# A change to a kernel

A Trainium2 kernel in raw Bass. Each change is traced through the code before it is run; then its result is given, and at the end why.

## The inputs

From the reference program:

~~~python
D_MODEL = 1024
BATCH = 1
SEQ = 1024
DEPTH = 1
DEC_BATCH = 8
DEC_SEQ = 1
PAST_LEN = 256
PAGE_SIZE = 128
N_HEADS = 8
HEAD_DIM = 64
V_DIM = 2 * HEAD_DIM
QK_WIDTH = N_HEADS * 2 * HEAD_DIM
ATTN_WIDTH = N_HEADS * V_DIM
ROPE_THETA = 10000.0
Q_BLOCK = 128
POOL_WINDOWS = (2, 4, 8, 16)
POOL_GROUPS = len(POOL_WINDOWS)
POOL_GROUP_DIM = 128
POOL_WIDTH = POOL_GROUPS * POOL_GROUP_DIM
POOL_OUT_DIM = D_MODEL // POOL_GROUPS
POOL_BUF = max(POOL_WINDOWS) - 1
N_BRANCHES = 2
IN_COLS = 2 * QK_WIDTH + ATTN_WIDTH + POOL_WIDTH + N_BRANCHES * D_MODEL
N_GROUPS = 4
EXPERTS_PER_GROUP = 4
N_EXPERTS = N_GROUPS * EXPERTS_PER_GROUP
TOP_K_IN_GROUP = 2
EXPERT_FF = D_MODEL // 4
LN_EPS = 1e-5
SUBLN_EPS = 1e-5
N_MOD = 6
kernel_name = "hybrid_pool_diffattn_hmoe_decode_step"
~~~

The reference program's inputs, by name, type and shape:

~~~text
x_prompt: float32 [1, 1024, 1024]
x_sample: float32 [8, 1, 1024]
cache_k: float32 [1, 20, 128, 8, 2, 64]
cache_v: float32 [1, 20, 128, 8, 128]
state_pool: float32 [1, 8, 15, 512]
page_table: int32 [8, 2]
c_prompt: float32 [1, 1024]
c_sample: float32 [8, 1024]
w_ada: float32 [1, 1024, 6144]
b_ada: float32 [1, 6144]
w_in: float32 [1, 1024, 5632]
lambda_q1: float32 [1, 64]
lambda_k1: float32 [1, 64]
lambda_q2: float32 [1, 64]
lambda_k2: float32 [1, 64]
subln_g: float32 [1, 128]
w_pool: float32 [1, 4, 128, 256]
pool_scale: float32 [1, 1024]
w_out: float32 [1, 1024, 1024]
ln1_g: float32 [1, 1024]
ln1_b: float32 [1, 1024]
w_group: float32 [1, 1024, 4]
b_group: float32 [1, 4]
w_router: float32 [1, 1024, 16]
b_router: float32 [1, 16]
w_e_gate: float32 [1, 16, 1024, 256]
w_e_up: float32 [1, 16, 1024, 256]
w_e_down: float32 [1, 16, 256, 1024]
ln2_g: float32 [1, 1024]
ln2_b: float32 [1, 1024]
~~~

## The kernel

This version passes the check below. Parts that the changes do not touch are left out, as marked.

~~~python
from contextlib import ExitStack
import numpy as np
import concourse.bass as bass
from concourse import mybir
F32 = mybir.dt.float32
F32R = mybir.dt.float32r
BF16 = mybir.dt.bfloat16
I32 = mybir.dt.int32
U32 = mybir.dt.uint32
ALU = mybir.AluOpType
ACT = mybir.ActivationFunctionType
AX = mybir.AxisListType
P = 128
D = 1024
KC = D // P
SEQ = 1024
NS = 8
T = SEQ + NS
PIECE = T // 3
NT = SEQ // P
# ... lines 21 to 81 left out
    def __init__(self, sem, per, first=0):
        self.sem, self.per, self.first = sem, per, first
    def wait(self, eng, h, k):
        eng.wait_ge(self.sem, h * self.per + (self.first + k + 1))
    def wait_first(self, eng, k):
        eng.wait_ge(self.sem, k + 1)
class Again:
    def __init__(self, sem, last):
        self.sem, self.last = sem, last
    def wait(self, eng, value):
        eng.wait_ge(self.sem, self.last + value)
class Chain:
    def __init__(self, eng, sem):
        self.eng, self.sem, self.base, self.n = eng, sem, 0, 0
# ... lines 96 to 118 left out
def _build(nc, ctx, I, O):
    def sb(name, shape, dt):
        return ctx.enter_context(nc.sbuf_tensor(name, shape, dt))
    def sem(name):
        return ctx.enter_context(nc.semaphore(name))
# ... lines 124 to 148 left out
    ident, ones = const("ident"), const("ones")
# ... lines 150 to 152 left out
    OB = ctx.enter_context(nc.psum_tensor("OB", [P, 512], F32))
# ... lines 154 to 159 left out
    lamt = smp.take(4)
    sublng = smp.take(1)
    pscale = smp.take(8)
    modT = smp.take(144, 16, 9)
# ... lines 164 to 207 left out
    xr = f.take(9 * D, 9, D)
    crow = f.take(D)
    AW = 256
    modrow = [crow[:, D - AW * (b + 1):D - AW * b] for b in range(3)]
    ada_from = f.at - 3 * AW
    badab = [f.take(AW) for _ in range(3)]
    sTc = f.take(72, 8, 9)
    adaw = [f.take(KC * AW, KC, AW) for _ in range(2)]
# ... lines 216 to 221 left out
    hs32 = f.take(64, 8, 8)
    NADA = NMOD * D // AW
    EARLY = 8
    CHUNK = [0, 4, 1, 5, 2, 6, 3, 7] + list(range(EARLY, NADA))
    ABUF = [n % 3 for n in range(EARLY)] + [(n - EARLY) % 3 for n in range(EARLY, NADA)]
    LANES = 4
    LW = AW // LANES
# ... lines 229 to 233 left out
    hT = [r.take(KC * T, KC, T) for _ in range(2)]
    whl = [[r.take(KC * P, KC, P) for _ in range(2)] for _ in range(2)]
# ... lines 236 to 241 left out
    ada_row = sem("ada_row")
    ada_st = [sem(f"ada_st{i}") for i in range(3)]
    cT_done, silu_done, cT_copied = sem("cT_done"), sem("silu_done"), sem("cT_copied")
    modT_done, modT_copied = sem("modT_done"), sem("modT_copied")
    xT_done, h_hi, h_lo, hs_ready = sem("xT_done"), sem("h_hi"), sem("h_lo"), sem("hs_ready")
    h_full = sem("h_full")
    late_copied = sem("late_copied")
    lam_exp = sem("lam_exp")
    lam_sum = sem("lam_sum")
# ... lines 251 to 270 left out
    w_landed = [sem(f"w_landed{i}") for i in range(2)]
    w_hi = Event(sem("w_hi"), 5, 4)
    w_lo = Event(sem("w_lo"), 5, 4)
# ... lines 274 to 299 left out
    q32, k32, v32 = f.take(T), f.take(T), f.take(T)
    assert f.at - 3 * T >= ada_one + KC * AW // 2 - KC * P
    swp = [f.take(PIECE) for _ in range(2)]
    wraw2 = [f.take(KC * P, KC, P) for _ in range(2)]
    wraw = wraw2
    assert f_pool <= f.at - 2 * KC * P and f.at - KC * P <= NF - 1344
# ... lines 306 to 313 left out
    qhl = [r2.take(SEQ) for _ in range(2)]
    khl = [r2.take(SEQ) for _ in range(2)]
    vhl = [r2.take(SEQ, 8, P) for _ in range(2)]
# ... lines 317 to 338 left out
    mt32 = [at(a).rearrange("p (k n) -> p k n", k=KC) for a in (0, 1024, 2064)]
# ... lines 340 to 344 left out
    h2T = at(10968).rearrange("p (k n) -> p k n", k=KC)
# ... lines 346 to 349 left out
    wrgv = f.take(KC * 20, KC, 20)
    brg = f.take(20)
    rlv = f.take(180, 9, 20)
    wrg_wide = [F[:, 21240 + 20 * k:21240 + 20 * k + 32] for k in range(KC)]
    lane_sum, lane_sel = [at(7344 + P * i, P) for i in range(2)], at(7600, 20)
    lane_bank = [OB[:, 256 + P * i:256 + P * i + P] for i in range(2)]
    lanes_ready, lanes_copied = Again(pnT_ready.sem, H), Again(w8_done.sem, H)
    assert f.at <= NF - 18 * SLOT_TILES - P
    r3 = Pool_(R, NR)
    wo = [r3.take(KC * D, KC, D) for _ in range(2)]
    r3.at = 2 * KC * T
    mhl = [[r3.take(D, KC, P) for _ in range(2)] for _ in range(3)]
    WB = [AB[:, :], S[:, 0:1024], S[:, 1024:2048]]
    off3 = resum[:, 0:1]
    TABLES = 13
    def at3(n):
        t = NT if n == 0 else n - 1
        return t, NS if n == 0 else P
    wo_landed = [Again(ld_ada[i], 32 * ABUF.count(i)) for i in range(3)] + [Again(swap_landed[i], 64 * 3 * H) for i in range(2)]
    x3_landed, X3 = pool_st, 16 * 4
    off3_done, norm3_done = Again(comb.sem, 8 * H), Again(wt_hi.sem, 10 * H)
    mb_hi, mb_lo = Again(v_hi.sem, H), Again(bd_done.sem, H)
    wo_hi, wo_lo = sem("wo_hi"), sem("wo_lo")
    tab_landed = sem("tab_landed")
    m_landed = [Again(sem(f"m_landed{i}"), 0) for i in range(2)] + [Again(state_st, 16)]
# ... lines 375 to 410 left out
    r3.at = KC * 512 * 4 + 2 * D * 2
    row_hot = r3.take(18 * P, 18, P)
    r3.at = KC * 512 * 2
# ... lines 414 to 419 left out
    raw_g, raw_u = [[at(a, KC * FF).rearrange("p (k n) -> p k n", k=KC) for a in pair] for pair in ((12000, 0), (14048, 2048))]
# ... lines 421 to 427 left out
    gu = [[r4.take(KC * 512, KC, 512) for _ in range(2)] for _ in range(2)]
    dn = [[r4.take(2 * D, 2, D) for _ in range(2)] for _ in range(2)]
    hg = [[r4.take(D, KC, P) for _ in range(2)] for _ in range(2)]
# ... lines 431 to 443 left out
    f = Pool_(F, NF)
    f.at = 11264
    total5 = [f.take(1) for _ in range(3)]
    nmean5 = [f.take(1) for _ in range(3)]
    square5 = [f.take(1) for _ in range(3)]
    rstd5 = [f.take(1) for _ in range(3)]
    aident = f.take(P)
    assert f.at <= 12000
    f.at = f_tables
    g2b, l2g, l2b = [f.take(D) for _ in range(3)]
    x5_landed = [Again(ld_c, 48), Again(ld_x, 16 * 9), Again(ld_small, 16 * 8)]
    y5_landed = [Again(s_, 16 * (SLOT_TILES // 2)) for s_ in xg_landed] + [Again(sem(f"y5_landed{i}"), 0) for i in range(2, NT + 1)]
# ... lines 456 to 462 stand in the diff
    N_CHUNKS = 5 * H
    def chunk_of(s):
        if s < 3:
            return 0, s
        h, j = divmod(s - 3, 5)
        if h == H - 1:
            return h, 3 + j
        return (h + 1, j) if j < 3 else (h, j)
    def kind(g):
        h, c = chunk_of(g // 3)
        return h, 3 * c + g % 3
    def step_pieces(h, i):
# ... lines 475 to 478 left out
    PBANK = (PB, TB[1])
    UBANK = (TB[1], TB[1], TB[1], Sb[0])
    POOLBANK = (TB[0], OB)
    def late_after(n):
        return [EARLY + 2 + n + (n > 5) + (n > 8) + e for e in range(2 if n in (5, 8) else 1)]
    SQBANK = (Sb[1], Sb[3], TB[0])
    SQLAST = (Sb[2], OB, TB[0])
    LAST = 9 + 15 * (H - 1)
    def chunk_split(eng, s):
        eng.wait_ge(w_hi.sem, U_CHUNKS + s + 1)
        eng.wait_ge(w_lo.sem, U_CHUNKS + s + 1)
# ... lines 490 to 502 left out
    def _(sp):
        with nc.allow_non_contiguous_dma(reason="small tables by feature"):
# ... lines 505 to 507 left out
            def mod_store(n):
                sp.dma_start(mod_d[:, CHUNK[n] * AW:(CHUNK[n] + 1) * AW], modrow[ABUF[n]][0:9, 0:AW]).then_inc(ada_st[ABUF[n]], 16)
            def ada(n):
                b, col = ABUF[n], CHUNK[n] * AW
                if ada_turn(n) > 1:
                    sp.wait_ge(ada_row, max(m for m in range(n) if ABUF[m] == b) + 1)
                if n >= EARLY + 3:
                    mod_store(n - 3)
                sp.dma_start(adaw[b], w_ada[:, :, col:col + AW]).then_inc(ld_ada[b], 16)
                sp.dma_start(badab[b][0:9, 0:AW], I["b_ada"][:, col:col + AW].to_broadcast([9, AW])).then_inc(ld_ada[b], 16)
            ada(0)
            ada(1)
            for t in range(NT):
                sp.dma_start(xr[:, t, :], x_p[t * P:(t + 1) * P, :]).then_inc(ld_x, 16)
                if t == 3:
                    ada(2)
            sp.dma_start(xr[0:NS, NT, :], x_s).then_inc(ld_x, 16)
            for n in range(3, EARLY):
                ada(n)
            sp.dma_start(cossin, I["rope"]).then_inc(ld_small, 16)
            sp.dma_start(sublng, I["subln_g"][0].rearrange("(p o) -> p o", o=1)).then_inc(ld_small, 16)
            sp.dma_start(pscale, I["pool_scale"][0].rearrange("(k p) -> p k", p=P)).then_inc(ld_small, 16)
# ... lines 530 to 540 stand in the diff
                h, c = chunk_of(s)
                chunk_split(sp, s - 2)
# ... lines 543 to 549 stand in the diff
                w_lo.wait_first(sp, g - 2)
                wchunk(UC + g * P, g % 2)
                ada(EARLY + g + 1)
            for n in range(EARLY + 5, NADA):
                ada(n)
                if n == EARLY + 7:
                    sp.dma_start(O[7][0, :, 0:BUF - 1, :], I["state_pool"][0, :, 1:BUF, :]).then_inc(state_st, 16)
                if n == EARLY + 10:
                    chunk(0)
                if n == EARLY + 14:
                    chunk(1)
            for n in range(NADA - 3, NADA):
                sp.wait_ge(ada_row, n + 1)
# ... lines 563 to 567 left out
            def swap(g):
                h, n = kind(g)
                turn = 6 * h + n
                cols = slice((n % 3) * PIECE, (n % 3 + 1) * PIECE)
                dst, src_rows = swp[turn % 2], (q32, k32)[n // 3][:, cols]
# ... lines 573 to 699 left out
            for b in range(3):
                sp.wait_ge(ada_st[b], 16 * ABUF[EARLY:].count(b))
# ... lines 702 to 760 left out
            for t in range(NT + 1):
                out_ready.wait(sp, t + 1)
                sp.dma_start(y_p[t * P:(t + 1) * P, :] if t < NT else y_s, ya[t][0:P if t < NT else NS, :]).then_inc(out_st.sem, 16)
                if t == 2:
                    sp.dma_start(x5[NT][0:NS, :], x1_d[SEQ:T, :]).then_inc(x5_landed[2].sem, 16)
                    sp.dma_start(g2s[0:NS, :], mod_d[1:9, 5 * D:6 * D]).then_inc(tab5, 16)
            out_st.wait(sp, 16 * (NT + 1))
    @block.tensor
    def _(pe):
        mm, tr = nc.tensor.matmul, nc.tensor.transpose
        def mm3(out, w, m, start=True, stop=True):
            mm(out, w[0], m[1], start=start, stop=False)
            mm(out, w[1], m[0], start=False, stop=False)
            return mm(out, w[0], m[0], start=False, stop=stop)
        pe.wait_ge(ld_c, 48)
        pe.wait_ge(silu_done, 1)
        for k in range(KC):
            last = tr(TB[0][:, 9 * k:9 * k + 9], crow[0:9, k * P:(k + 1) * P], ident[0:9, 0:9])
        last.then_inc(cT_done, 1)
        pe.wait_ge(cT_copied, 1)
# ... lines 781 to 787 stand in the diff
            if n:
                pe.wait_ge(modT_copied, n)
            for q in range(2):
                last = tr(OB[:, 9 * q:9 * q + 9], modrow[n % 3][0:9, q * P:(q + 1) * P], ident[0:9, 0:9])
            last.then_inc(modT_done, 1)
        def x_columns(q):
            for m in range(4 * q, 4 * q + 4):
                if m == 0:
                    pe.wait_ge(ld_x, 16 * 9)
                if m >= 2:
                    pe.wait_ge(h_full, m - 1)
                for t in range(4):
                    last = tr(TB[m % 2][:, t * P:(t + 1) * P], xr[:, 4 * (m % 2) + t, (m // 2) * P:(m // 2 + 1) * P], ident)
                last.then_inc(xT_done, 1)
        for n in range(EARLY):
            if n >= 4:
                pe.wait_ge(ada_row, n - 3)
            ada(n, Sb[n % 4])
            if n >= 1:
# ... lines 807 to 812 stand in the diff
            pe.wait_ge(ld_ada[ABUF[n]], 32 * ada_turn(n))
            if n >= EARLY + 2:
                pe.wait_ge(late_copied, n - EARLY - 1)
            bank = Sb[2 + n % 2]
            for k in range(KC):
                for j in range(LANES):
                    last = mm(bank[32 * j:32 * j + 9, 0:LW], sTc[:, k, :], adaw[ABUF[n]][:, k, LW * j:LW * j + LW],
                              start=(k == 0), stop=(k == KC - 1), skip_group_check=True)
# ... lines 821 to 830 stand in the diff
            for k in range(KC):
                mm(bank[:, 0:PIECE], whl[b][0][:, k, :], x[1][:, k, :], start=(k == 0), stop=False)
                mm(bank[:, 0:PIECE], whl[b][0][:, k, :], x[0][:, k, :], start=False, stop=False)
            low()
            for k in range(KC):
                last = mm(bank[:, 0:PIECE], whl[b][1][:, k, :], x[0][:, k, :], start=False, stop=(k == KC - 1))
            return last
        def state_columns():
            pe.wait_ge(ld_pool, 16)
            for g in range(4):
                last = tr(TB[0][:, 120 * g:120 * g + 120], stt[0:120, g * P:(g + 1) * P], ident[0:120, 0:120])
            last.then_inc(stT_ready, 1)
        def turn_u(g):
# ... lines 844 to 846 left out
            tr(UBANK[g][0:BUF, 0:P], ubuf[g % 2][:, 16 + SEQ - BUF:16 + SEQ], ident)
            tr(UBANK[g][0:NS, P:2 * P], ubuf[g % 2][:, 16 + SEQ:16 + T], ident).then_inc(uT_ready, 1)
# ... lines 849 to 858 left out
        for g in range(4):
            w_hi.wait_first(pe, g)
            for s in range(3):
# ... lines 862 to 864 left out
                piece(g % 2, s, Sb[n % 2], lambda: w_lo.wait_first(pe, g)).then_inc(piece_ready.sem, 1)
# ... lines 866 to 874 left out
        def proj(g):
            if g % 3 == 0:
                pe.wait_ge(w_hi.sem, U_CHUNKS + g // 3 + 1)
            if g >= 2:
                copied(pe, g - 2)
            piece(g // 3 % 2, g % 3, PBANK[g % 2],
                  lambda: pe.wait_ge(w_lo.sem, U_CHUNKS + g // 3 + 1) if g % 3 == 0 else None).then_inc(piece_ready.sem, 1)
        def kv_rows(h, n):
# ... lines 883 to 887 left out
            bank = Sb[1 + 2 * (n % 2)]
            if n < 4:
                rows = (k32, v32)[n // 2]
                for t in range(4):
                    last = tr(bank[:, t * P:(t + 1) * P], rows[:, (4 * (n % 2) + t) * P:(4 * (n % 2) + t + 1) * P], ident)
            else:
                tr(bank[0:NS, 0:P], k32[:, SEQ:T], ident)
                last = tr(bank[0:NS, P:2 * P], v32[:, SEQ:T], ident)
            last.then_inc(kt_ready.sem, 1)
        def scores(h, i):
# ... lines 898 to 907 left out
            for a in range(0, L, 512):
                n = min(512, L - a)
                for x, y in ((0, 1), (1, 0), (0, 0)):
                    for m in range(2):
                        half = slice(HD * m, HD * m + HD)
                        mm(S[:, m * SEQ + a:m * SEQ + a + n], qhl[x][half, i * P:(i + 1) * P], khl[y][half, a:a + n],
                           start=(x == 0 and y == 1), stop=(x == 0 and y == 0), skip_group_check=True)
            for m in range(2):
                last = mm(S[:, m * SEQ + i * P:m * SEQ + L], identb[:, :], maskb[:, :], start=False, stop=True, skip_group_check=True)
            last.then_inc(s_ready.sem, 1)
        def turn(h, n):
# ... lines 919 to 934 left out
            for j in range(2):
                for t in range(2):
                    last = tr(TB[0][:, (2 * j + t) * P:(2 * j + t + 1) * P],
                              block_rows(h, 2 * p + t)[:, (2 * g + j) * P:(2 * g + j + 1) * P], ident)
            last.then_inc(t_ready.sem, 1)
        def product(h, n):
# ... lines 941 to 948 left out
            for j in range(2):
                last = mm3(OB[:, 0:256], [v[:, 2 * g + j, :] for v in vhl], [w[:, j, :] for w in wt[n % 2]],
                           start=(g == 0 and j == 0), stop=(g == p and j == 1))
            last.then_inc(pv_done.sem, 1)
        def queries(h):
            kt_copied.wait(pe, h, 4)
            bd_done.wait(pe, h, 0)
            for b in range(2):
                last = mm(Sb[1 + 2 * b], ones, Bd[:, 4 * b:4 * b + 4, :], start=True, stop=True)
            last.then_inc(qbc_ready.sem, 1)
        def squares(h):
# ... lines 960 to 967 left out
            for c in range(3):
                mm((SQBANK if h < H - 1 else SQLAST)[c][:, 0:PIECE], ones, sqr[:, c * PIECE:(c + 1) * PIECE], start=True, stop=True).then_inc(ms_ready.sem, 1)
        def page_rows(h):
            sT_done.wait(pe, h, 0)
            wt_lo.wait(pe, h, 2)
            for j in range(2):
                tr(TB[0][0:16, j * P:(j + 1) * P], sT[:, j, :], ident)
            mm(TB[0][0:16, PAST:PAST + 1], sE[:, :, :], ones[:, 0:1], start=True, stop=True).then_inc(sT_ready.sem, 1)
        def page_columns(h):
            pn_done.wait(pe, h, 0)
            wt_lo.wait(pe, h, 4)
            for j in range(2):
                tr(TB[0][:, j * 16:j * 16 + 16], ps32[0:16, j * P:(j + 1) * P], ident[0:16, 0:16])
            mm(TB[0][0:NS, 32:33], const("sel")[0:16, :], ps32[0:16, PAST:PAST + 1], start=True, stop=True).then_inc(pnT_ready.sem, 1)
        def page_values(h):
# ... lines 983 to 985 left out
            mm(TB[0][0:NS, 0:P], dgw[0:NS, :], vso, start=True, stop=False, skip_group_check=True)
# ... lines 987 to 991 left out
        def sample_columns(h):
            os_copied.wait(pe, h, 0)
            mm(TB[0][:, 0:NS], os32, const("lane"), start=True, stop=True).then_inc(osT_ready.sem, 1)
# ... lines 995 to 1115 left out
        def project(n, q, ks):
# ... lines 1117 to 1121 left out
            for k in ks:
                last = mm3(WB[b][:, 512 * q:512 * q + 512], [m[:, k, :] for m in mhl[b]],
                           [w[:, k, 512 * q:512 * q + 512] for w in wo], start=(k == 0), stop=(k == KC - 1))
            if q == 1 and ks[-1] == KC - 1:
                last.then_inc(wout_ready, 1)
        def turn_rows3(n, c, bank):
# ... lines 1128 to 1130 left out
            if bank is T0:
                pe.wait_ge(h2T_copied, 2 * n + c)
            for k in range(4 * c, 4 * c + 4):
                last = tr(bank[:, (k % 4) * P:(k % 4) * P + rows], h2t[n % 2][0:rows, k * P:(k + 1) * P], ident[0:rows, 0:rows])
            last.then_inc(h2T_ready, 1)
        def router(n):
# ... lines 1137 to 1140 left out
            for r in range(2):
                for j in range(4):
                    last = mm(lane_bank[n % 2][32 * j:32 * j + 32, 0:rows], wrg_wide[4 * r + j], h2T[:, 4 * r + j, 0:rows],
                              start=(r == 0), stop=(r == 1), skip_group_check=True)
            last.then_inc(lanes_ready.sem, 1)
        def logits(n):
            t, rows = at3(n)
            lanes_copied.wait(pe, n + 1)
            mm(OB[0:rows, 20 * t:20 * t + 20], lane_sum[n % 2][:, 0:rows], lane_sel, start=True, stop=True, skip_group_check=True).then_inc(rl_ready, 1)
# ... lines 1150 to 1174 left out
        mm(TB[1][:, 0:160], onesb[:, :], Mb[:, :], start=True, stop=True)
        mm(T0[:, 0:160], trib[:, :], Mb[:, :], start=True, stop=True).then_inc(pos_ready, 1)
        for c in range(2):
            pe.wait_ge(onehots, c + 1)
            for t in range(NT + 1):
                n, rows = 9 * c + t, P if t < NT else NS
                last = mm(OB[:, 0:SLOT_TILES], row_hot[0:rows, n, :], tile_tok[0:rows, n, :], start=(n == 0), stop=(n == 17))
        last.then_inc(idx_ready, 1)
        stage_end(pe, 1)
        def turn_rows(n, b, landed, later):
# ... lines 1185 to 1187 left out
            for k in range(KC):
                last = tr(TB[k // 4][:, (k % 4) * P:(k % 4 + 1) * P], xg[b][:, k * P:(k + 1) * P], ident)
# ... lines 1190 to 1192 left out
        def gate_up(n, b, later):
# ... lines 1194 to 1197 left out
            for q in range(2):
# ... lines 1199 to 1201 left out
                for k in range(4 * q, 4 * q + 4):
                    last = mm3(Sb[b], [x[:, k, :] for x in hg[b]], [w[:, k, :] for w in gu[b]], start=(k == 0), stop=(k == KC - 1))
            last.then_inc(gu_used, 1)
        def turn_act(n, later):
# ... lines 1206 to 1208 left out
            for c in range(2):
                last = tr(PB[:, c * P:(c + 1) * P], av[:, c * P:(c + 1) * P], ident)
# ... lines 1211 to 1223 left out
        def tile4(n, b, landed, before, more=True):
# ... lines 1225 to 1232 left out
        for c in range(2):
            for t in range(NT + 1):
                n, rows = 9 * c + t, P if t < NT else NS
                last = mm(PB[:, 0:SLOT_TILES], row_hot[0:rows, n, :].bitcast(F32), tile_w[0:rows, n, :], start=(n == 0), stop=(n == 17))
# ... lines 1237 to 1249 left out
        for t in range(NT + 1):
            rows = P if t < NT else NS
            bank = WB[t % 3]
            x5_landed[t // 4].wait(pe, 16 * 4 if t < NT else 16)
            if t >= 3:
                square_done.wait(pe, t - 2)
            for q in range(2):
                cols = slice(512 * q, 512 * q + 512)
                mm(bank[0:rows, cols], aident[0:rows, 0:rows], x5[t][0:rows, cols], start=True, stop=False)
            mul5.wait(pe, t + 1)
            for q in range(2):
                cols = slice(512 * q, 512 * q + 512)
                last = mm(bank[0:rows, cols], ident[0:rows, 0:rows], ya[t][0:rows, cols], start=False, stop=True)
            last.then_inc(sum5.sem, 1)
    @block.scalar
    def _(act):
        A = Chain(act, a_chain)
        def sig(ins, event, h, k):
            ins.then_inc(event.sem, 1)
            event.wait(act, h, k)
        def act_(out, in_, func=ACT.Copy, **kw):
            return nc.scalar.activation(out, in_, func, **kw)
        act.wait_ge(ld_c, 48)
        act_(crow[0:9, :], crow[0:9, :], ACT.Silu).then_inc(silu_done, 1)
# ... lines 1274 to 1292 stand in the diff
            if g:
                act.wait_ge(pool_ready, 6 * g)
            act_(wpr[0], wp32[:, g, :]).then_inc(pl_hi, 1)
            act.wait_ge(pooled_done, g + 1)
            act_(plr[0], pooled).then_inc(pl_hi, 1)
        def u_rows(g):
            act.wait_ge(uT_ready, g + 1)
            if g:
                act.wait_ge(u_st, 32 * g)
            act_(upo[0:BUF, :], UBANK[g][0:BUF, 0:P]).then_inc(uT_copied, 1)
            act_(uso[0:NS, :], UBANK[g][0:NS, P:2 * P]).then_inc(uT_copied, 1)
            act.wait_ge(uT_copied, 2 * g + 2)
            act.dma_start(O[4][0, 0, :, g * P:(g + 1) * P], upo[0:BUF, :]).then_inc(u_st, 16)
# ... lines 1306 to 1318 left out
        def late(n):
            act.wait_ge(ada_done, n + 1)
            if n >= EARLY + 3:
                act.wait_ge(ada_st[ABUF[n]], 16 * late_turn(n))
            for j in range(LANES):
                last = act_(modrow[ABUF[n]][0:9, LW * j:LW * j + LW], Sb[2 + n % 2][32 * j:32 * j + 9, 0:LW])
            last.then_inc(late_copied, 1)
        def split(s):
            act.wait_ge(w_landed[s % 2], raw_landed(s))
            if s >= 2:
                ready(act, 3 * (s - 2) + 2)
            act_(whl[s % 2][0], wraw2[s % 2]).then_inc(w_hi.sem, 1)
        def take(g):
            h, n = kind(g)
            cols = slice((n % 3) * PIECE, (n % 3 + 1) * PIECE)
# ... lines 1334 to 1343 left out
            bank = PBANK[g % 2][:, 0:PIECE]
            if n < 9:
                act_((q32, k32, v32)[n // 3][:, cols], bank).then_inc(piece_copied.sem, 1)
            elif n < 12:
# ... lines 1348 to 1355 left out
                act_(gate0[turn % 2] if h < H - 1 else q32[:, cols], bank, ACT.Tanh, scale=0.5).then_inc(piece_copied.sem, 1)
            else:
                act_((gate1 if h < H - 1 else k32)[:, cols], bank, ACT.Tanh, scale=0.5).then_inc(piece_copied.sem, 1)
            if g % 3 == 2 and g // 3 + 2 < N_CHUNKS and g != 8:
                split(g // 3 + 2)
        def rows(h, n):
# ... lines 1362 to 1368 left out
            if n == 0 and h == 0:
                for b in range(3):
                    act.wait_ge(ada_st[b], 16 * ABUF[EARLY:].count(b))
            bank = Sb[1 + 2 * (n % 2)]
            if n < 4:
                act_((kout, vt32)[n // 2][:, 4 * (n % 2):4 * (n % 2) + 4, :], bank.rearrange("p (a b) -> p a b", a=4)).then_inc(kt_copied.sem, 1)
            else:
                act_(kso, bank[0:NS, 0:P])
                act_(vso, bank[0:NS, P:2 * P]).then_inc(kt_copied.sem, 1)
        def operands_qk(h):
# ... lines 1379 to 1381 left out
            act_(qhl[0], q32[:, 0:SEQ], ACT.Copy, scale=SCALE)
            act_(khl[0], k32[:, 0:SEQ]).then_inc(qk_hi.sem, 1)
# ... lines 1384 to 1388 left out
        def exps(h, i):
# ... lines 1390 to 1393 left out
            act_(Pr[:, 0, 0:L], S[:, 0:L], ACT.Exp, bias=nmax[:, 0:1], accum_out=esum[:, 0:1])
            act_(Pr[:, 1, 0:L], S[:, SEQ:SEQ + L], ACT.Exp, bias=nmax[:, 1:2], accum_out=esum[:, 1:2]).then_inc(exp_done.sem, 1)
# ... lines 1396 to 1400 left out
        def outputs(h, p):
# ... lines 1402 to 1404 left out
            act_(O32[:, 256 * p:256 * p + 256], OB[:, 0:256]).then_inc(o_copied.sem, 1)
# ... lines 1406 to 1411 left out
        def inverse_rms(h):
# ... lines 1413 to 1416 left out
            act_(sqr, sqr, ACT.Exp, scale=-0.5).then_inc(rst_done.sem, 1)
        def page_exps(h):
            smx_done.wait(act, h, 0)
            act_(ps32[0:16, 0:PAST + 1], TB[0][0:16, 0:PAST + 1], ACT.Exp, scale=SCALE, bias=snm[0:16, :], accum_out=sss[0:16, :]).then_inc(sexp_done.sem, 1)
# ... lines 1421 to 1425 left out
        def sample_columns(h):
            osT_ready.wait(act, h, 0)
            act_(O32[:, SEQ:T], TB[0][:, 0:NS]).then_inc(osT_copied.sem, 1)
# ... lines 1429 to 1443 left out
        late(EARLY)
        late(EARLY + 1)
        w_split(1)
        for g in range(4):
            if 1 <= g < 3:
                w_split(g + 1)
# ... lines 1450 to 1588 left out
        def columns(n, c, bank):
# ... lines 1590 to 1593 left out
            act_(h2T[:, 4 * c:4 * c + 4, 0:rows], bank[:, :].rearrange("p (a b) -> p a b", a=4)[:, :, 0:rows]).then_inc(h2T_copied, 1)
# ... lines 1595 to 1668 left out
        act_(rt36[0], rt36[1], ACT.Exp).then_inc(route_exp_done, 1)
        act.wait_ge(route_exp, 2)
        act_(r9[2], r9[3], ACT.Exp).then_inc(route_exp_done, 1)
        act.wait_ge(route_exp_done, 2)
        act.wait_ge(h2T_copied, 18)
        def gate_up_hi(n, b, landed):
            act.wait_ge(e_landed[b], landed)
            for q in range(2):
                k = slice(4 * q, 4 * q + 4)
# ... lines 1678 to 1706 left out
        def tile4(n, b, i, before, more=True):
# ... lines 1708 to 1719 left out
        act.wait_ge(wout_ready, NT + 1)
# ... lines 1721 to 1735 left out
        def total(t):
            rows = P if t < NT else NS
            sum5.wait(act, t + 1)
            act_(x5[t][0:rows, :], WB[t % 3][0:rows, :], ACT.Identity, accum_out=total5[t % 3][0:rows, :]).then_inc(total_done.sem, 1)
        def squared(t):
            rows = P if t < NT else NS
            mean_done.wait(act, t + 1)
            act_(WB[t % 3][0:rows, :], x5[t][0:rows, :], ACT.Square, bias=nmean5[t % 3][0:rows, :], accum_out=square5[t % 3][0:rows, :]).then_inc(square_done.sem, 1)
            square_done.wait(act, t + 1)
            act_(rstd5[t % 3][0:rows, :], square5[t % 3][0:rows, :], ACT.Sqrt, scale=1.0 / D, bias=const("eps")[0:rows, :]).then_inc(std5.sem, 1)
        for t in range(NT + 1):
# ... lines 1747 to 1749 left out
        squared(NT)
    @block.vector
    def _(dve):
        V = Chain(dve, v_chain)
        TT, TS, STT = nc.vector.tensor_tensor, nc.vector.tensor_scalar, nc.vector.scalar_tensor_tensor
# ... lines 1755 to 1757 left out
        def mark(ins, semaphore, value):
            ins.then_inc(semaphore, 1)
            dve.wait_ge(semaphore, value)
        def rsum(out, in_):
            return nc.vector.tensor_reduce(out, in_, AX.X, ALU.add)
        def rmax(out, in_):
            return nc.vector.tensor_reduce(out, in_, AX.X, ALU.max)
        dve.wait_ge(ld_c, 48)
        V(nc.vector.tensor_copy(maskb[:, :], const("mask")))
        V(nc.vector.tensor_copy(identb[:, :], ident))
        V(nc.vector.tensor_copy(trib[:, :], const("tri")))
        V(nc.vector.tensor_copy(onesb[:, :], ones))
        dve.wait_ge(cT_done, 1)
        nc.vector.tensor_copy(sTc, TB[0][:, 0:72].rearrange("p (a b) -> p a b", a=8)).then_inc(cT_copied, 1)
        def h_part(m):
            dve.wait_ge(xT_done, m + 1)
            if m >= 2:
                dve.wait_ge(h_lo, m - 1)
# ... lines 1776 to 1782 stand in the diff
            mark(TS(modT[:, 2 * c:2 * c + 2, :], OB[:, 0:18].rearrange("p (a b) -> p a b", a=2), 1.0 if c >= 4 else 0.0, None, ALU.add),
                 modT_copied, n + 1)
        for n in range(EARLY):
            ada_sum(n, Sb[n % 4])
            if n >= 1:
                mod_columns(n - 1)
# ... lines 1789 to 1806 stand in the diff
        V(TT(coef, const("coef_b"), neglam, ALU.mult))
# ... lines 1808 to 1813 stand in the diff
        V(nc.vector.memset(sA[:, 0:16], 0.0))
        V(nc.vector.memset(sB[:, 0:16], 0.0))
        dve.wait_ge(stT_ready, 1)
        mark(nc.vector.tensor_copy(stall, TB[0][:, 0:480].rearrange("p (g n) -> p g n", g=4)), stT_copied, 1)
        def pooled_rows(g, win):
            ub = ubuf[g % 2]
            piece_copied.wait_first(dve, 3 * g + 2)
            cur = ub
            for l in range(g + 1):
                w, dst = 1 << l, (sA, sB)[l % 2]
                V(TT(dst[:, 16:16 + SEQ], cur[:, 16:16 + SEQ], cur[:, 16 - w:16 - w + SEQ], ALU.add))
                cur = dst
            V(TT(cur[:, 16:32], cur[:, 16:32], const("corr")[:, 16 * g:16 * g + 16], ALU.mult))
            V(STT(out=pooled[:, 0:SEQ], in0=cur[:, 16:16 + SEQ], scalar=1.0 / win, in1=ub[:, 16:16 + SEQ], op0=ALU.mult, op1=ALU.subtract))
            V(rsum(ssum, stall[:, g, :].rearrange("p (b r) -> p b r", b=NS)[:, :, 16 - win:BUF]))
            us = ub[:, 16 + SEQ:16 + T]
            V(TT(ssum, ssum, us, ALU.add))
            mark(STT(out=pooled[:, SEQ:T], in0=ssum, scalar=1.0 / win, in1=us, op0=ALU.mult, op1=ALU.subtract), pooled_done, g + 1)
            dve.wait_ge(pl_hi, 2 * g + 1)
            mark(TT(wpr[1], wp32[:, g, :], wpr[0].bitcast(F32), ALU.subtract), pool_split, 2 * g + 1)
            dve.wait_ge(pl_hi, 2 * g + 2)
            mark(TT(plr[1], pooled, plr[0].bitcast(F32), ALU.subtract), pool_split, 2 * g + 2)
        for g, win in enumerate(WIN):
            pooled_rows(g, win)
        def rope(g):
            h, n = kind(g)
            turn = 6 * h + n
            cols = slice((n % 3) * PIECE, (n % 3 + 1) * PIECE)
            rows, other = (q32, k32)[n // 3][:, cols], swp[turn % 2]
            dve.wait_ge(swap_landed[turn % 2], 64 * (turn // 2 + 1))
            V(TT(rows, rows, cosT[:, cols], ALU.mult))
            V(TT(other, other, sinT[:, cols], ALU.mult))
            TT(rows, rows, other, ALU.add).then_inc(piece_rope.sem, 1)
        def operands_qk(h):
            piece_rope.wait(dve, h, 5)
            V(nc.vector.tensor_copy(qs, q32[:, SEQ:T]))
            V(nc.vector.tensor_copy(ks, k32[:, SEQ:T]))
            qk_hi.wait(dve, h, 0)
            V(STT(out=qhl[1], in0=q32[:, 0:SEQ], scalar=SCALE, in1=qhl[0].bitcast(F32), op0=ALU.mult, op1=ALU.subtract))
            TT(khl[1], k32[:, 0:SEQ], khl[0].bitcast(F32), ALU.subtract).then_inc(qk_lo.sem, 1)
        def operands_v(h):
            v_hi.wait(dve, h, 0)
            TT(vhl[1], vt32, vhl[0].bitcast(F32), ALU.subtract).then_inc(v_lo.sem, 1)
        def sample_queries(h):
            if h == 0:
                dve.wait_ge(u_st, 16 * 8)
                for b in range(3):
                    dve.wait_ge(ada_st[b], 16 * ABUF[EARLY:].count(b))
                V(nc.vector.memset(os32, 0.0))
            TT(Bd, ident.rearrange("p (o f) -> p o f", o=1).to_broadcast([P, 8, P]),
               qs.rearrange("p (b o) -> p b o", o=1).to_broadcast([P, 8, P]), ALU.mult).then_inc(bd_done.sem, 1)
        def maxima(h, i):
            L = (i + 1) * P
            s_ready.wait(dve, h, i)
            if i < 4:
                nc.vector.tensor_reduce(nmax[:, 0:1], S[:, 0:L], AX.X, ALU.max, negate=True)
                nc.vector.tensor_reduce(nmax[:, 1:2], S[:, SEQ:SEQ + L], AX.X, ALU.max, negate=True).then_inc(smax.sem, 1)
            else:
                nc.vector.tensor_reduce(nmax, S[:, :].rearrange("p (m n) -> p m n", m=2)[:, :, 0:L], AX.X, ALU.max, negate=True).then_inc(smax.sem, 1)
        def combine(h, i):
# ... lines 1874 to 1886 left out
            STT(out=w, in0=Pr[:, 1, 0:L], scalar=resum[:, 1:2], in1=w, op0=ALU.mult, op1=ALU.add).then_inc(comb.sem, 1)
        def weights(h, n):
            wt_hi.wait(dve, h, n)
            TT(wt[n % 2][1], TB[0][:, :].rearrange("p (a b) -> p a b", a=2), wt[n % 2][0].bitcast(F32), ALU.subtract).then_inc(wt_lo.sem, 1)
# ... lines 1891 to 1914 left out
        def page_columns(h):
# ... lines 1916 to 1920 left out
            TS(dgw[0:NS, :], ident[0:NS, 0:NS], TB[0][0:NS, 32:33], None, ALU.mult).then_inc(w8_done.sem, 1)
        def pool_gate(h, k):
# ... lines 1923 to 1926 left out
            cols = slice(k * PIECE, (k + 1) * PIECE)
            STT(out=poolc[:, cols], in0=gate0[turn % 2] if h < H - 1 else q32[:, cols], scalar=1.0, in1=poolc[:, cols], op0=ALU.add, op1=ALU.mult).then_inc(gate0_used.sem, 1)
        def merge(h):
# ... lines 1930 to 1932 left out
            V(STT(out=O32, in0=gate1 if h < H - 1 else k32, scalar=1.0, in1=O32, op0=ALU.add, op1=ALU.mult))
# ... lines 1934 to 1938 left out
            TT(poolc, poolc, O32, ALU.add).then_inc(merged.sem, 1)
        def tables3():
# ... lines 1941 to 1946 left out
            V(TT(lane_sel, ident[:, 0:20], ident[:, 32:52], ALU.add))
            for j in range(2, 4):
                V(TT(lane_sel, lane_sel, ident[:, 32 * j:32 * j + 20], ALU.add))
            V(TS(sc2b, sc2b, 1.0, None, ALU.add))
            V(TS(sc2s[0:NS, :], sc2s[0:NS, :], 1.0, None, ALU.add))
        def w_out_lo(k):
            dve.wait_ge(wo_hi, k + 1)
            TT(wo[1][:, k, :], wo32[k % 5], wo[0][:, k, :].bitcast(F32), ALU.subtract).then_inc(wo_lo, 1)
        def merged_lo(n):
            b, rows, heads = n % 3, at3(n)[1], 7 if n < 3 else 8
            dve.wait_ge(m_hi, n + 1)
            TT(mhl[b][1][:, 0:heads, 0:rows], mt32[b][:, 0:heads, 0:rows], mhl[b][0][:, 0:heads, 0:rows].bitcast(F32), ALU.subtract)\
                .then_inc(m_lo, 1)
        def last_lo(n):
            t, rows = at3(n)
            mb_hi.wait(dve, n + 1)
            TT(mhl[n][1][:, 7, 0:rows], poolc[:, t * P:t * P + rows], mhl[n][0][:, 7, 0:rows].bitcast(F32), ALU.subtract).then_inc(mb_lo.sem, 1)
# ... lines 1964 to 1967 left out
        def chunk_lo(h, i):
            for g in step_pieces(h, i):
                c = g // 3 + 2
                if g % 3 == 2 and c < N_CHUNKS:
                    if c == 5:
                        dve.wait_ge(w_lo.sem, U_CHUNKS + 5)
                    dve.wait_ge(w_landed[c % 2], raw_landed(c))
                    dve.wait_ge(w_hi.sem, U_CHUNKS + c + 1)
                    TT(whl[c % 2][1], wraw2[c % 2], whl[c % 2][0].bitcast(F32), ALU.subtract).then_inc(w_lo.sem, 1)
# ... lines 1977 to 2100 left out
        V(TT(rlv[:, 0:NT, :], OB[:, 0:20 * NT].rearrange("p (t n) -> p t n", t=NT),
             brg.rearrange("p (o n) -> p o n", o=1).to_broadcast([P, NT, 20]), ALU.add))
        V(TT(rlv[0:NS, NT, :], OB[0:NS, 20 * NT:20 * NT + 20], brg[0:NS, :], ALU.add))
# ... lines 2104 to 2114 left out
        mark(TT(rt36[1], gl, bc(r9[0], 4), ALU.subtract), route_exp, 1)
# ... lines 2116 to 2121 left out
        V(STT(out=esel, in0=oh1, scalar=-BIG, in1=esel, op0=ALU.mult, op1=ALU.add))
        first_max(esel, r9[3], slotf[:, :, 0:4], oh2)
        mark(TT(r9[3], r9[3], r9[2], ALU.subtract), route_exp, 2)
        for M, oh in ((M14, oh1), (M24, oh2)):
            V(TT(M, hg44, oh.rearrange("p t (o e) -> p t o e", o=1).to_broadcast([P, 9, 4, 4]), ALU.mult))
        V(TT(M12, M1, M2, ALU.add))
        mark(TT(Mb[:, :].rearrange("p (e j) -> p j e", e=16)[:, 1:10, :], M12, bc(const("valid"), 16), ALU.mult), m_mask, 1)
# ... lines 2129 to 2131 left out
        V(scan(pref, segs, TB[1][:, 0:160], 0.0, ALU.mult, ALU.add))
        by_expert = pref.rearrange("p (e j) -> p e j", e=16)
        V(TS(cnti[:, :], by_expert[:, :, 9:10].rearrange("p e o -> p (e o)"), float(P - 1), float(P), ALU.add, ALU.max))
        V(TS(cnti[:, :], cnti[:, :], 7, 7, ALU.arith_shift_right, ALU.logical_shift_left))
        V(nc.vector.tensor_copy(cnt, cnti[:, :]))
        V(scan(base[:, 1:NE + 1], cnt, cnt, 0.0, ALU.add, ALU.max))
        V(TT(slotf, T0[:, 0:160].rearrange("p (e j) -> p j e", e=16)[:, 1:10, :], pref.rearrange("p (e j) -> p j e", e=16)[:, 0:9, :], ALU.add))
        V(TT(slotf, slotf, base[:, 0:16].rearrange("p (o e) -> p o e", o=1).to_broadcast([P, 9, 16]), ALU.add))
# ... lines 2140 to 2146 left out
        V(TT(slotb, slot2, slotr, ALU.subtract))
# ... lines 2148 to 2151 left out
        for c in range(2):
            half = slice(9 * c, 9 * c + 9)
            V(TT(row_hot[:, half, :], row_ids.rearrange("p (o r) -> p o r", o=1).to_broadcast([P, 9, P]),
                 slot_r[:, half, :].to_broadcast([P, 9, P]), ALU.is_equal))
            mark(TT(tile_tok[:, half, :], tile_hot[:, half, :].bitcast(F32), tokens, ALU.mult), onehots, c + 1)
        dve.wait_ge(route_exp_done, 2)
        V(rsum(r9[0], rt36[0]))
        V(TS(r9[3], r9[2], 1.0, None, ALU.add))
# ... lines 2160 to 2164 left out
        mark(nc.vector.tensor_copy(idxs[:, :], OB[:, 0:SLOT_TILES]), slots_done, 1)
# ... lines 2166 to 2172 left out
        def gate_lo(n, b):
            for q in range(2):
                k = slice(4 * q, 4 * q + 4)
                dve.wait_ge(g_hi, n * 4 + (2 * q + 1))
                TT(gu[b][1][:, k, 0:FF], raw_g[b][:, k, :], gu[b][0][:, k, 0:FF].bitcast(F32), ALU.subtract).then_inc(g_lo, 1)
                dve.wait_ge(g_hi, n * 4 + (2 * q + 2))
                TT(gu[b][1][:, k, FF:2 * FF], raw_u[b][:, k, :], gu[b][0][:, k, FF:2 * FF].bitcast(F32), ALU.subtract).then_inc(u_lo, 1)
# ... lines 2180 to 2184 left out
        def act_lo(n):
            dve.wait_ge(avT_hi, n + 1)
            TT(aT[1], PB[:, 0:FF].rearrange("p (a b) -> p a b", a=2), aT[0].bitcast(F32), ALU.subtract).then_inc(avT_lo, 1)
        def rows_lo(n, b):
            for q in range(2):
                dve.wait_ge(hg_hi, n * 2 + (q + 1))
                TT(hg[b][1][:, 4 * q:4 * q + 4, :], TB[q][:, :].rearrange("p (a b) -> p a b", a=4),
                   hg[b][0][:, 4 * q:4 * q + 4, :].bitcast(F32), ALU.subtract).then_inc(hg_lo, 1)
        def down_lo(n, b):
            for c in range(2):
                dve.wait_ge(dn_hi, n * 2 + (c + 1))
                TT(dn[b][1][:, c, :], raw_d[b][:, c, :], dn[b][0][:, c, :].bitcast(F32), ALU.subtract).then_inc(dn_lo, 1)
        def tile4(n, b, before, more=True):
# ... lines 2198 to 2207 left out
        mark(nc.vector.tensor_copy(wslot[:, :], PB[:, 0:SLOT_TILES]), ws_copied, 1)
# ... lines 2209 to 2218 left out
        TS(aident, ident, ALPHA, None, ALU.mult).then_inc(unit5.sem, 1)
        dve.wait_ge(tab5, 48)
        V(TS(g2b, g2b, 1.0, None, ALU.add))
        def gated5(t):
            rows, y, g2 = P if t < NT else NS, ya[t], g2b if t < NT else g2s
            y = y[0:rows, :]
            y5_landed[t].wait(dve, 32)
            if t < 2:
                V(TT(y, y, yb[t], ALU.add))
            if t == NT:
                dve.wait_ge(tab5, 64)
                V(TS(g2s[0:NS, :], g2s[0:NS, :], 1.0, None, ALU.add))
            TT(y, y, g2[0:rows, :], ALU.mult).then_inc(mul5.sem, 1)
        def mean5(t):
            rows = P if t < NT else NS
            total_done.wait(dve, t + 1)
            TS(nmean5[t % 3][0:rows, :], total5[t % 3][0:rows, :], -1.0 / D, None, ALU.mult).then_inc(mean_done.sem, 1)
        def affine5(t):
            rows = P if t < NT else NS
            x, r = x5[t][0:rows, :], rstd5[t % 3][0:rows, :]
            std5.wait(dve, t + 1)
            V(STT(out=x, in0=x, scalar=nmean5[t % 3][0:rows, :], in1=l2g[0:rows, :], op0=ALU.add, op1=ALU.mult))
            V(nc.vector.reciprocal(r, r))
            STT(out=ya[t][0:rows, :], in0=x, scalar=r, in1=l2b[0:rows, :], op0=ALU.mult, op1=ALU.add).then_inc(out_ready.sem, 1)
        for t in range(NT + 3):
            if t <= NT:
                gated5(t)
            if 1 <= t <= NT + 1:
                mean5(t - 1)
            if t >= 2:
# ... lines 2249 to 2263 stand in the diff
            b = ABUF[n]
            pool.wait_ge(late_copied, n - EARLY + 1)
            pool.wait_ge(ld_ada[b], 32 * ada_turn(n))
            nc.gpsimd.tensor_tensor(modrow[b][0:9, 0:AW], modrow[b][0:9, 0:AW], badab[b][0:9, 0:AW], ALU.add).then_inc(ada_row, 1)
        def chunk_rest(c):
            pool.wait_ge(w_landed[c % 2], raw_landed(c))
            pool.wait_ge(w_hi.sem, U_CHUNKS + c + 1)
            nc.gpsimd.tensor_tensor(whl[c % 2][1], wraw2[c % 2], whl[c % 2][0].bitcast(F32), ALU.subtract).then_inc(w_lo.sem, 1)
        late(EARLY)
        late(EARLY + 1)
        w_rest(1)
        for n in range(12):
            if n in (3, 6):
                w_rest(n // 3 + 1)
# ... lines 2278 to 2299 left out
        def gather5(t, c, dst, **kw):
            rows = P if t < NT else NS
# ... lines 2302 to 2309 left out
        for t in range(2, NT + 1):
            y5_landed[t].wait(pool, 16)
            gather5(t, 1, ya[t], compute_op=ALU.add)
            if t + 3 <= NT:
                if t + 3 == NT - 1:
                    mul5.wait(pool, 2)
                if t + 3 == NT:
# ... lines 2317 to 2322 left out
OUTS = [(1, SEQ, D), (NS, 1, D), (1, 1, SEQ, H, 2, HD), (1, 1, SEQ, H, P), (1, 1, BUF, 512),
        (1, NS, 1, H, 2, HD), (1, NS, 1, H, P), (1, NS, BUF, 512)]
def kernel(**inputs):
# ... lines 2326 to 2330 left out
    for name in INS + ["cst", "rope"]:
        a = np.ascontiguousarray(cst if name == "cst" else rope if name == "rope" else inputs[name])
        arrays[f"in_{name}"] = a
        ins[name] = nc.dram_tensor(f"in_{name}", a.shape, mybir.dt.from_np(a.dtype), kind="ExternalInput").ap()
# ... lines 2335 to 2338 left out
~~~

## The check

Each version is built for the chip and then run in the instruction-level simulator with its race detector on. The run must end, and the outputs must be finite and agree with the reference within bounds. A version can fail by a data race, a semaphore race, a deadlock, NaN or inf, wrong values, a read of memory that it has not written, or a refusal by the build. The simulator fills memory that was never written with NaN and refuses most reads of bytes that still belong to an earlier tile.

## Change 1, to the kernel above

~~~diff
--- before.py
+++ after.py
@@ -456,7 +456,7 @@
     out_st = Again(stT_ready, 1)
     tab5 = sem("tab5")
     mul5, sum5 = Again(h_full, 16), Again(ld_pool, 16)
-    square_done, std5, mean_done, total_done = Again(h_hi, 17), Again(h_lo, 16), Again(xT_done, 17), Again(modT_copied, EARLY)
+    square_done, std5, mean_done, total_done = Again(h_hi, 17), Again(h_lo, 16), Again(xT_done, 16), Again(modT_copied, EARLY)
     out_ready, unit5 = Again(ada_done, NADA), Again(uT_copied, 8)
     COLS = (QC, KCOL, VC, GPC, GAC)
     U_CHUNKS = 4
@@ -530,11 +530,12 @@
             sp.dma_start(pt[:, :], I["page_table"].rearrange("b j -> (b j)").rearrange("(o n) -> o n", o=1)).then_inc(ld_small, 16)
             for m, name in enumerate(("lambda_q1", "lambda_k1", "lambda_q2", "lambda_k2")):
                 sp.dma_start(lamv[:, m, :], I[name].to_broadcast([P, 64])).then_inc(ld_small, 16)
-            ada(EARLY)
-            ada(EARLY + 1)
             def wchunk(col, b):
                 sp.dma_start(wraw[b], w_in[:, :, bass.ds(col, P)]).then_inc(w_landed[b], 16)
             wchunk(UC, 0)
+            ada(EARLY)
+            ada(EARLY + 1)
+            ada(EARLY + 2)
             sp.wait_ge(ld_small, 16 * 8)
             stage_end(sp, 0)
             def chunk(s):
@@ -543,7 +544,6 @@
                 sp.dma_start(wraw2[s % 2], w_in[:, :, COLS[c] + h * P:COLS[c] + (h + 1) * P]).then_inc(w_landed[s % 2], 16)
             sp.dma_start(stt[0:120, :], I["state_pool"][0].rearrange("b r c -> (b r) c")).then_inc(ld_pool, 16)
             wchunk(UC + P, 1)
-            ada(EARLY + 2)
             sp.dma_start(wp32, I["w_pool"][0].rearrange("g p n -> p g n")).then_inc(wp_landed, 16)
             for g in range(2, 4):
                 w_hi.wait_first(sp, g - 2)
@@ -781,7 +781,9 @@
         def ada(n, bank):
             pe.wait_ge(ld_ada[ABUF[n]], 32 * ada_turn(n))
             for k in range(KC):
-                last = mm(bank[0:9, 0:AW], sTc[:, k, :], adaw[ABUF[n]][:, k, :], start=(k == 0), stop=(k == KC - 1))
+                for j in range(LANES):
+                    last = mm(bank[32 * j:32 * j + 9, 0:LW], sTc[:, k, :], adaw[ABUF[n]][:, k, LW * j:LW * j + LW],
+                              start=(k == 0), stop=(k == KC - 1), skip_group_check=True)
             last.then_inc(ada_done, 1)
         def modulation(n):
             pe.wait_ge(ada_row, n + 1)
@@ -807,6 +809,10 @@
                 modulation(n - 1)
             if n >= 2 and n % 2 == 0:
                 x_columns(n // 2 - 1)
+            if n == 4:
+                for k in range(KC):
+                    last = tr(OB[:, 64 + NS * k:64 + NS * k + NS], xr[0:NS, NT, k * P:(k + 1) * P], ident[0:NS, 0:NS])
+                last.then_inc(cT_done, 1)
         modulation(EARLY - 1)
         x_columns(EARLY // 2 - 1)
         def late(n):
@@ -821,10 +827,6 @@
             last.then_inc(ada_done, 1)
         late(EARLY)
         late(EARLY + 1)
-        pe.wait_ge(modT_copied, 8)
-        for k in range(KC):
-            last = tr(OB[:, NS * k:NS * k + NS], xr[0:NS, NT, k * P:(k + 1) * P], ident[0:NS, 0:NS])
-        last.then_inc(xT_done, 1)
         stage_end(pe, 0)
         def piece(b, s, bank, low):
             x = [t[:, :, s * PIECE:(s + 1) * PIECE] for t in hT]
@@ -1274,19 +1276,20 @@
         def h_hi_part(m):
             act.wait_ge(h_full, m + 1)
             act_(hT[0][:, m // 2, 512 * (m % 2):512 * (m % 2) + 512], h32[m % 2]).then_inc(h_hi, 1)
-        for m in range(16):
-            h_hi_part(m)
-        act.wait_ge(hs_ready, 1)
-        act_(hT[0][:, :, SEQ:T], hs32).then_inc(h_hi, 1)
-        act.wait_ge(lam_sum, 1)
-        act_(lamt[:, 0:2], lamt[:, 2:4], ACT.Exp).then_inc(lam_exp, 1)
-        act.wait_ge(h_hi, 17)
         def w_split(g):
             act.wait_ge(w_landed[g % 2], 16 * (g // 2 + 1))
             if g >= 2:
                 piece_ready.wait_first(act, 3 * (g - 2) + 2)
             act_(whl[g % 2][0], wraw[g % 2]).then_inc(w_hi.sem, 1)
-        w_split(0)
+        for m in range(16):
+            h_hi_part(m)
+            if m == 11:
+                act.wait_ge(lam_sum, 1)
+                act_(lamt[:, 0:2], lamt[:, 2:4], ACT.Exp).then_inc(lam_exp, 1)
+                w_split(0)
+        act.wait_ge(hs_ready, 1)
+        act_(hT[0][:, :, SEQ:T], hs32).then_inc(h_hi, 1)
+        act.wait_ge(h_hi, 17)
         stage_end(act, 0)
         def pool_operands(g):
             act.wait_ge(wp_landed, 16)
@@ -1776,7 +1779,10 @@
             mark(TS(h32[m % 2], TB[m % 2][:, :], modT[:, 8 + m // 2, 0:1], modT[:, m // 2, 0:1], ALU.mult, ALU.add), h_full, m + 1)
         def ada_sum(n, bank):
             dve.wait_ge(ada_done, n + 1)
-            mark(TT(modrow[ABUF[n]][0:9, 0:AW], bank[0:9, 0:AW], badab[ABUF[n]][0:9, 0:AW], ALU.add), ada_row, n + 1)
+            for j in range(LANES):
+                cols = slice(LW * j, LW * j + LW)
+                last = TT(modrow[ABUF[n]][0:9, cols], bank[32 * j:32 * j + 9, 0:LW], badab[ABUF[n]][0:9, cols], ALU.add)
+            mark(last, ada_row, n + 1)
         def mod_columns(n):
             c = CHUNK[n]
             dve.wait_ge(modT_done, n + 1)
@@ -1789,18 +1795,16 @@
             if n >= 2 and n % 2 == 0:
                 for m in range(2 * n - 4, 2 * n):
                     h_part(m)
-        mod_columns(EARLY - 1)
-        for m in range(12, 16):
-            h_part(m)
-        dve.wait_ge(xT_done, 17)
-        V(TT(hs32, OB[:, 0:64].rearrange("p (k b) -> p k b", k=8), modT[:, 8:16, 1:9], ALU.mult))
-        mark(TT(hs32, hs32, modT[:, 0:8, 1:9], ALU.add), hs_ready, 1)
-        dve.wait_ge(h_hi, 17)
-        V(TT(hT[1][:, :, SEQ:T], hs32, hT[0][:, :, SEQ:T].bitcast(F32), ALU.subtract))
         dve.wait_ge(ld_small, 16 * 8)
         V(TT(lamv[:, 0, :], lamv[:, 0, :], lamv[:, 1, :], ALU.mult))
         V(TT(lamv[:, 1, :], lamv[:, 2, :], lamv[:, 3, :], ALU.mult))
         mark(rsum(lamt[:, 2:4], lamv[:, 0:2, :]), lam_sum, 1)
+        mod_columns(EARLY - 1)
+        dve.wait_ge(cT_done, 2)
+        V(TT(hs32, OB[:, 64:128].rearrange("p (k b) -> p k b", k=8), modT[:, 8:16, 1:9], ALU.mult))
+        for m in range(12, 16):
+            h_part(m)
+        mark(TT(hs32, hs32, modT[:, 0:8, 1:9], ALU.add), hs_ready, 1)
         dve.wait_ge(lam_exp, 1)
         V(TT(neglam, lamt[:, 1:2], lamt[:, 0:1], ALU.subtract))
         V(TS(neglam, neglam, LAM_INIT, None, ALU.subtract))
@@ -1808,6 +1812,8 @@
         V(TT(coef, coef, const("coef_a"), ALU.add))
         V(TS(sublng, sublng, (1.0 - LAM_INIT) * 0.5, None, ALU.mult))
         V(TS(pscale, pscale, 0.5, None, ALU.mult))
+        dve.wait_ge(h_hi, 17)
+        V(TT(hT[1][:, :, SEQ:T], hs32, hT[0][:, :, SEQ:T].bitcast(F32), ALU.subtract))
         stage_end(dve, 0)
         V(nc.vector.memset(ubuf[0][:, 0:16], 0.0))
         V(nc.vector.memset(ubuf[1][:, 0:16], 0.0))
@@ -2249,15 +2255,16 @@
                 affine5(t - 2)
     @block.gpsimd
     def _(pool):
+        def w_rest(g):
+            pool.wait_ge(w_landed[g % 2], 16 * (g // 2 + 1))
+            w_hi.wait_first(pool, g)
+            nc.gpsimd.tensor_tensor(whl[g % 2][1], wraw[g % 2], whl[g % 2][0].bitcast(F32), ALU.subtract).then_inc(w_lo.sem, 1)
         for m in range(16):
             cols = slice(512 * (m % 2), 512 * (m % 2) + 512)
             pool.wait_ge(h_hi, m + 1)
             nc.gpsimd.tensor_tensor(hT[1][:, m // 2, cols], h32[m % 2], hT[0][:, m // 2, cols].bitcast(F32), ALU.subtract).then_inc(h_lo, 1)
-        def w_rest(g):
-            pool.wait_ge(w_landed[g % 2], 16 * (g // 2 + 1))
-            w_hi.wait_first(pool, g)
-            nc.gpsimd.tensor_tensor(whl[g % 2][1], wraw[g % 2], whl[g % 2][0].bitcast(F32), ALU.subtract).then_inc(w_lo.sem, 1)
-        w_rest(0)
+            if m == 11:
+                w_rest(0)
         pool.wait_ge(h_lo, 16)
         stage_end(pool, 0)
         def late(n):
~~~

### Trace

1. The hunks, in order.
 - `mean_done` offset on `xT_done` goes 17 -> 16.
 - SP: `wchunk(UC, 0)` moves ahead of `ada(8)` and `ada(9)`, and `ada(10)` moves ahead of `stage_end(sp, 0)` (`wraw[0]`, `adaw[2]`, `badab[2]`, `ld_ada`, `w_landed[0]`).
 - PE `ada`: one [9, 256] output becomes four lanes at partitions 0, 32, 64, 96, 64 columns each, in `Sb[n % 4]`.
 - PE: the sample transposes move from the stage's end to `n == 4`, into `OB[:, 64:128]`, signalling `cT_done` instead of `xT_done`; `wait modT_copied 8` goes.
 - ACT: the lambda exp and `w_split(0)` move to after `h_hi_part(11)`.
 - DVE `ada_sum`: four adds. DVE tail: the lambda sums, the `hs32` product and the low part of the samples move.
 - Pool: `w_rest(0)` moves to after m = 11.

2. `xT_done` count. `x_columns(0..3)` gives 16 increments, and the seventeenth is removed. `mean_done` waits for 16 + t + 1 with increments from `mean5`, so base 16 matches. The DVE `wait_ge(xT_done, 17)` is removed as well. `h_hi` still has 17 increments (16 parts and the samples) and keeps base 17. `cT_done` now ends at 2; no printed `Again` uses it, and the left-out lines cannot be judged. Both increments come from PE in order, and DVE waits for 1, then 2.

3. SP `ada` waits. `ABUF` is 0,1,2,0,1,2,0,1 and then 0,1,2 for n = 8, 9, 10. `ada(8)` waits `ada_row` >= 7, `ada(9)` >= 8, `ada(10)` >= 6 (m = 5). For n = 10 the earlier readers are PE's `ada(5)` and DVE's `ada_sum(5)`, and `ada_row` 6 follows both. `ld_ada[2]` had reached 64 before PE ran n = 5, so the next 32 cannot fill an earlier wait. `mod_store` begins at n = 11, unchanged.

4. Does the earlier `wchunk(UC, 0)` overwrite live bytes? It used to follow `ada_row` >= 8; the last wait in front of it is now that of `ada(7)`, `ada_row` >= 5. The placement of `wraw[0]` is in left-out lines, but the printed passing order limits it.
 - The late `ada` loads ran with no order against the `wraw` loads, so `adaw`, `badab`, `modrow` and `sTc` are live alongside `wraw`.
 - `xr` was still read by `x_columns(3)` with no order against that DMA. A contiguous block of 1024 words inside `xr` would include columns 768 and up, which m = 12..15 read; the sample rows were read later still.
 - `h32`, `hs32` and `lamv` were also in use after `ada_row` 8.
 What remains is data last used between row 5 and row 8, and no printed buffer has such a life. Closed as far as the lines show.

5. PE lanes. For each k and j the output is `bank[32 * j:32 * j + 9, 0:64]`, with start at k = 0. The Trainium skill's PSUM page puts a first matmul's clearing at bank x quadrants written. The four lanes sit in different quadrants, so lane 1's start does not erase lane 0. The output partitions 0/32/64/96 are legal column tiles, and the stationary operand is [128, 9]. Columns 64j..64j+63 of `adaw` cover 256. Reuse of `Sb[n % 4]` from n = 4 waits `ada_row` >= n - 3, which the last of the four adds signals.

6. DVE lane adds. `in0` is PSUM at partition 32j and `in1` is SBUF at partition 0, output at partition 0. Is the difference refused? The skill's Vector page compares the start partitions of SBUF inputs only, and its hang needs two SBUF tensor inputs in different quadrants. Here there is one SBUF input. One PSUM input is allowed. The four outputs are disjoint columns, none reads another's result, and the Vector queue is strict FIFO, so the increment on the last follows the others. For `modrow` at n = 3, `ada_sum(3)` overwrites buffer 0 after `mod_columns(1)`, whose `modT_done` 2 follows PE's read of row 0. At n = 0 the bytes belonged to `crow`, and DVE has passed `cT_done` 1.

7. Does the new write of `OB` collide with `mod_columns(3)`? At n = 4 PE runs `ada(4)`, `modulation(3)`, `x_columns(1)`, then the eight transposes. DVE reads `OB[:, 0:18]` after `modT_done` 4, and PE waits for no `modT_copied` 4 here. Same bank and quadrants, so disjoint columns would not help. But `x_columns(1)` at m = 7 waits `h_full` >= 6, i.e. `h_part(5)`. DVE at n = 4 runs `ada_sum(4)`, `mod_columns(3)`, and only then `h_part(4..7)`; `mod_columns(3)` is a `mark`, waited for at once. So `h_full` 6 proves the read is over. Closed by `pe.wait_ge(h_full, m - 1)`.

8. Afterwards `modulation(4)` waits `modT_copied` 4 and writes columns 0:18. Its reader waits `modT_done` 5, after the earlier PE writes, since matmuls complete in order. Columns 64:128 are not written by `modulation(4..7)`; a cleared bit leaves data alone. `xr[0:NS, NT, :]` has landed: `x_columns(0)` at n = 2 waited `ld_x` 144. DVE reads `OB[:, 64:128]` after `mod_columns(7)` and `cT_done` 2; PE has then issued its last OB write of the stage, and `late(8)`, `late(9)` use `Sb[2]`, `Sb[3]`.

9. The removed `pe.wait_ge(modT_copied, 8)` also ordered PE behind `mod_columns(7)`. `x_columns(3)` still waits `h_full` >= 14 at m = 15, after `mod_columns(7)` on DVE. The `hs32` product lies before `h_part(12)` in DVE order, so `h_full` 14 covers that OB read too, chain waits included. Later OB users need no more from the barrier. `late(8)` overwrites `Sb[2]` after `modulation(7)` waited `ada_row` 8.

10. `hs32` values. All eight early chunks are in `modT` after `mod_columns(7)`: c = 0..3 give columns 0..7, c = 4..7 give 8..15 with the 1.0 added. The product reads 8:16 and the sum 0:8; the chain and `h_part` lie between them. ACT copies after `hs_ready`, and DVE's subtraction waits `h_hi` 17. Pool writes `hT[1]` columns below SEQ only, disjoint.

11. Is there a cycle around m = 11? DVE: n = 7, then the sums, which need `ld_small` 128. SP issues those eight loads behind waits no higher than `ada_row` 5. `lam_sum` follows. ACT, after `h_hi` 12, takes `lam_sum`, gives `lam_exp`, then waits `w_landed[0]` 16, which SP issues without a wait on `ada_row` 7. Pool, after `h_lo` 12, waits `w_hi` 1 from that split. DVE's `h_part(14)` needs `h_lo` 13, from Pool after `w_rest(0)`; nothing in that path needs `h_full` 15. `hs_ready` follows `h_part(15)`, which needs `h_lo` 14, available. DVE waits `h_hi` 17 only after `hs_ready`. No cycle. With the old position of the sums ACT would have blocked; they moved too.

12. Early writes of `whl[0]`. It is taken from `r` next to `hT`, separate from it. The late `adaw` buffers were live with it. `h32` is used without a bitcast where `hT` and `whl` need one, which points to the F32 tensor, not R. `w_rest` follows `w_split` by `w_hi`, and `piece(0, ...)` keeps its waits. `lamt[:, 2:4]` is complete at `lam_sum` 1, and `lam_exp` is still waited for before `neglam`.

13. Weighing. Counts, waits and operand forms agree, and no fault was found. The riskiest new access is the `OB[:, 64:128]` write beside DVE's read of `OB[:, 0:18]`; the `h_full` >= 6 wait in `x_columns(1)` closes it. What is left is buffer placement and possible reuse of `cT_done` in left-out lines. The forecast is that it passes.

Verdict before the run: it passes the check (chance of passing: 84 in 100).

### Result

The version passed the check. It also gave the right result on a Trainium2 chip.

## Why change 1 passed

A near version deadlocked:

~~~text
DeadlockException: Deadlock detected!
simulate(): machine quiescent with 11 timeline(s) still parked — deadlock:
  The program has branches, so an instruction said to be still to come may never run.
  Core 0: ACT is stuck at I-12212 (Activation, kernel.py:1273): xT_done (Sem121) is 25 and must be >= 26. Everything found on this core that adds to it has run; DVE I-15004 (TensorScalarPtr, kernel.py:2241) is the last in program order.
[cut]
~~~

From that version to this one:

~~~diff
--- before.py
+++ after.py
@@ -457,5 +457,5 @@
     tab5 = sem("tab5")
     mul5, sum5 = Again(h_full, 16), Again(ld_pool, 16)
-    square_done, std5, mean_done, total_done = Again(h_hi, 17), Again(h_lo, 16), Again(xT_done, 17), Again(modT_copied, EARLY)
+    square_done, std5, mean_done, total_done = Again(h_hi, 17), Again(h_lo, 16), Again(xT_done, 16), Again(modT_copied, EARLY)
     out_ready, unit5 = Again(ada_done, NADA), Again(uT_copied, 8)
     COLS = (QC, KCOL, VC, GPC, GAC)
~~~

The tail of the kernel reuses `xT_done` for `mean_done`, so its base must equal the increments made earlier. `x_columns(0)` to `x_columns(3)` give 4 × 4 = 16. The seventeenth stood after the sample transposes; change 1 moves those to `n == 4` and signals `cT_done` instead. `mean5` then adds nine, one for each t from 0 to 8, ending at 25.

`Again(xT_done, 16)` makes the last `mean_done.wait(act, t + 1)` ask for 16 + 9 = 25, which arrives. The near version kept 17 and asked for 26. Its message says exactly that: ACT is stuck, `xT_done` "is 25 and must be >= 26", and everything that adds to it has run. The only line that differs is this base. With 17, each earlier wait would also have asked for one mean more than its own; only the last had no further increment to meet it.

In the kernel before the change, base 17 was right because `last.then_inc(xT_done, 1)` followed the sample transposes. The rule, that a reused semaphore's base equals all its earlier increments, comes from the code's `Again` class; the message confirms the count.

The trace in hindsight. The forecast was right. Step 2 decided it: "`x_columns(0..3)` gives 16 increments, and the seventeenth is removed", so base 16 fits; the near version's 25 against 26 bears this out. Steps 2 and 4 rested partly on left-out lines, for other uses of `cT_done` and the placement of `wraw[0]`; the pass settles both for the simulator. Step 6 closed the increment on the fourth lane add by FIFO order. Step 13 called the `OB` write the riskiest; step 7's `h_full` >= 6 closes that, but no shown run broke it.

To carry over. When a change moves or removes an increment of a semaphore that a later stage reuses with a fixed offset, recount all earlier increments and check the last wait of the later stage against the final total.
